# A change to a kernel

A Trainium2 kernel in Tile. Each change is traced through the code before it is run; then its result is given, and at the end why.

## The inputs

From the reference program:

~~~python
D_MODEL = 1024
BATCH = 1
SEQ = 256
DEPTH = 2
MEM_LEN = 256
D_RG = 1024
RG_BLOCKS = 4
RG_BLOCK = D_RG // RG_BLOCKS
RG_C = 8.0
CONV_W = 4
D_ML = 1024
ML_HEADS = 4
ML_HEAD_DIM = D_ML // ML_HEADS
ML_CHUNK = 128
D_XA = 1024
XA_HEADS = 4
XA_HEAD_DIM = D_XA // XA_HEADS
N_BRANCH = 3
N_IN = 2 * D_RG + 2 * D_ML + 2 * ML_HEADS + D_XA + N_BRANCH * D_MODEL
D_FF = 3584
N_EXPERTS = 8
TOP_K = 2
MOE_BLOCK = 128
N_DENSE = (DEPTH + 1) // 2
N_MOE = DEPTH // 2
EPS = 1e-6
kernel_name = "hybrid_rglru_mlstm_memxattn_moe"
~~~

The reference program's inputs, by name, type and shape:

~~~text
x: float32 [1, 256, 1024]
mem: float32 [1, 256, 1024]
norm_mix_g: float32 [2, 1024]
w_in: float32 [2, 1024, 8200]
conv_rg_w: float32 [2, 4, 1024]
conv_rg_b: float32 [2, 1024]
rg_w_a: float32 [2, 4, 256, 256]
rg_b_a: float32 [2, 1024]
rg_w_x: float32 [2, 4, 256, 256]
rg_b_x: float32 [2, 1024]
rg_lambda: float32 [2, 1024]
conv_ml_w: float32 [2, 4, 1024]
conv_ml_b: float32 [2, 1024]
ml_w_q: float32 [2, 4, 256, 256]
ml_w_k: float32 [2, 4, 256, 256]
ml_w_v: float32 [2, 4, 256, 256]
ml_b_i: float32 [2, 4]
ml_b_f: float32 [2, 4]
ml_norm_g: float32 [2, 1024]
mem_norm_g: float32 [2, 1024]
w_kv: float32 [2, 1024, 2048]
w_br_rg: float32 [2, 1024, 1024]
w_br_ml: float32 [2, 1024, 1024]
w_br_xa: float32 [2, 1024, 1024]
b_merge: float32 [2, 3072]
w_out: float32 [2, 1024, 1024]
norm_ffn_g: float32 [2, 1024]
ffn_w1: float32 [1, 1024, 3584]
ffn_w3: float32 [1, 1024, 3584]
ffn_w2: float32 [1, 3584, 1024]
router_w: float32 [1, 1024, 8]
router_b: float32 [1, 8]
moe_w1: float32 [1, 8, 1024, 3584]
moe_w3: float32 [1, 8, 1024, 3584]
moe_w2: float32 [1, 8, 3584, 1024]
final_norm_g: float32 [1024]
~~~

## The kernel

This version passes the check below. Parts that the changes do not touch are left out, as marked.

~~~python
from contextlib import ExitStack
import concourse.bass as bass
import concourse.tile as tile
from concourse import mybir
from concourse._compat import with_exitstack
F32 = mybir.dt.float32
F32R = mybir.dt.float32r
I32 = mybir.dt.int32
U32 = mybir.dt.uint32
AF = mybir.ActivationFunctionType
OP = mybir.AluOpType
AX = mybir.AxisListType
P = 128
T = 256
D = 1024
KB = D // P
L = 2
H = 4
HD = 256
FF = 3584
NF = FF // 512
NE = 8
EPS = 1e-6
BIG = 1.0e4
RAWS = 6
PARTS = 5
PAD = 128
WS_AT = (16, 48)
WM_AT = (0, 0)
EVERY = 3
AHEAD = ((1, 0, 0), (3, 0, 0), (1, 0, 1), (3, 0, 1), (2, 0, 0))
PER = 160
(V_NORM, V_RGW, V_RGB, V_BA, V_BX, V_LAM, V_MLW, V_MLB, V_MLG, V_MEMG, V_BM, V_FFN) = (
    0, 8, 40, 48, 56, 64, 72, 104, 112, 120, 128, 152)
V_FIN = L * PER
V_BI = V_FIN + 8
V_RB = V_BI + 8 * L
NV = V_RB + NE
C_ID, C_TS, C_TI, C_MB, C_IO = 0, 128, 256, 384, 512
NC_ = C_IO + T
S_Q, S_U, S_AX, S_AY, S_G, S_K, S_BR, S_OUT = 0, 2, 4, 6, 8, 14, 16, 22
@with_exitstack
def trunk(ctx, tc, xT, memT, vecs, consts, lin, linm, gif, bdw, rtw, f1, f3, f2, e1, e3, e2, out):
    nc = tc.nc
    cp = ctx.enter_context(tc.tile_pool(name="cp", bufs=1))
    up = ctx.enter_context(tc.tile_pool(name="up", bufs=10))
    wp = ctx.enter_context(tc.tile_pool(name="wp", bufs=2))
    gp = ctx.enter_context(tc.tile_pool(name="gp", bufs=2))
    sp = ctx.enter_context(tc.tile_pool(name="sp", bufs=2))
    pp = ctx.enter_context(tc.tile_pool(name="pp", bufs=4, space=bass.MemoryType.PSUM))
    seq = [0]
    st = None
    def nm(s):
        seq[0] += 1
        return f"{s}{seq[0]}"
    def view(t, shape, at):
        size = 1
        for n in shape[1:]:
            size *= n
        t = t[:, at:at + size]
        n = [0, 0] + list(shape[2:])
        if len(shape) == 3:
            return t.rearrange("p (a b) -> p a b", b=n[2])
        if len(shape) == 4:
            return t.rearrange("p (a c b) -> p a c b", c=n[2], b=n[3])
        return t
    def unit(dt=F32, shape=(P, KB, T), name="u"):
        return up.tile(list(shape), dt, tag="u", name=nm(name))
    def bank(tag="mm"):
        return pp.tile([P, 512], F32, tag=tag, name=nm(tag))
    def small(shape, tag, dt=F32, bufs=2):
        return sp.tile(list(shape), dt, tag=tag, name=nm(tag), bufs=bufs)
    def scr(shape, dt=F32):
        return small(shape, "t2", dt, bufs=3)
    act = nc.scalar.activation
    dve = nc.vector
    stt = nc.vector.scalar_tensor_tensor
    vec = cp.tile([P, NV], F32, name="vec")
    con = cp.tile([P, NC_], F32, name="con")
    x = cp.tile([P, KB, T], F32, name="x")
    ident = con[:, C_ID:C_ID + P]
    ones = cp.tile([P, P], F32, name="ones")
    def lcol(l, off, b):
        return vec[:, l * PER + off + b:l * PER + off + b + 1]
    def mm(o, lhsT, rhs, start, stop, **kw):
        nc.tensor.matmul(o, lhsT, rhs, start=start, stop=stop, **kw)
    def transpose(o, i):
        n = i.shape[0]
        nc.tensor.transpose(o, i, con[0:n, C_ID:C_ID + n])
    def passes(o, wh, wl, xh, xl, first, last, **kw):
        mm(o, wh, xh, first, False, **kw)
        mm(o, wh, xl, False, False, **kw)
        mm(o, wl, xh, False, last, **kw)
    def split(hi, lo, src):
        act(hi, src, AF.Copy)
        dve.tensor_sub(lo, src, hi.bitcast(F32))
    def wload(src):
        halves = []
        for hf in range(2):
            raw = wp.tile(list(src.shape)[1:], F32, tag="raw", name=nm("raw"), bufs=RAWS)
            nc.sync.dma_start(raw, src[hf])
            halves.append(raw)
        return halves
    def half(shape, tag, at):
        return view(wp.tile([P, 1024 + PAD], F32R, tag=tag, name=nm(tag), bufs=PARTS), shape, at)
    def wsplit(src, at):
        shape = list(src.shape)
        hi, lo = half(shape, "whi", at[0]), half(shape, "wlo", at[1])
        split(hi, lo, src)
        return hi, lo
    def gated(shape):
        return [gp.tile(list(shape), F32R, tag=tag, name=nm(tag), bufs=2) for tag in ("gh_", "gl_")]
    def ws_half(raw, xh, xl, ps):
        for h in range(2):
            wh, wl = wsplit(raw[:, h * 4:(h + 1) * 4], WS_AT)
            for j in range(2):
                for k in range(4):
                    kk = h * 4 + k
                    passes(ps[:, j * T:(j + 1) * T], wh[:, k, j * P:(j + 1) * P], wl[:, k, j * P:(j + 1) * P],
                           xh[:, kk], xl[:, kk], kk == 0 and j == 0, kk == KB - 1, skip_group_check=True)
    def ws_slab(src, xh, xl, done):
        raw = wload(src)
        for hf in range(2):
            ps = bank()
            ws_half(raw[hf], xh, xl, ps)
            done(hf * 2, ps)
    def wm_slab(src, xh, xl, done):
        raw = wload(src)
        pss = [bank(), bank()]
        for q in range(4):
            wh, wl = wsplit(raw[q // 2][:, (q % 2) * 2:(q % 2 + 1) * 2], WM_AT)
            for t in range(2):
                for k in range(2):
                    kk = q * 2 + k
                    passes(pss[t], xh[:, kk, t * P:(t + 1) * P], xl[:, kk, t * P:(t + 1) * P], wh[:, k], wl[:, k],
                           kk == 0, kk == KB - 1)
        for t in range(2):
            done(t, pss[t])
    def recip_sqrt(o, src, scale, shape):
        s = scr(shape)
        act(s, src, AF.Sqrt, bias=eps, scale=scale)
        dve.reciprocal(o, s)
    def rstd_of(src):
        sq = unit(name="sq")
        ps = bank("ax")
        for b in range(0, KB, 2):
            act(sq[:, b:b + 2], src[:, b:b + 2], AF.Square)
            dve.tensor_add(sq[:, b], sq[:, b], sq[:, b + 1])
            mm(ps[:, :T], ones, sq[:, b], b == 0, b == KB - 2)
        r = small((P, T), "rstd", bufs=1)
        recip_sqrt(r, ps[:, :T], 1.0 / D, (P, T))
        return r
    def norm_split(src, gcol):
        r = rstd_of(src)
        hi = unit(F32R, name="nh")
        lo = unit(F32R, name="nl")
        for b in range(KB):
            t = small((P, T), "nt", bufs=2)
            stt(t, src[:, b], gcol(b), r, op0=OP.mult, op1=OP.mult)
            split(hi[:, b], lo[:, b], t)
        return hi, lo
    def log1p(o, t, shape, tag):
        a = small(shape, tag + "a")
        s = small(shape, tag + "s")
        s2 = small(shape, tag + "q")
# ... lines 166 to 170 left out
        for c in (15.0, 13.0, 11.0, 9.0, 7.0, 5.0, 3.0):
            stt(a, a, 1.0 / c, s2, op0=OP.add, op1=OP.mult)
        stt(o, a, 1.0, s, op0=OP.add, op1=OP.mult)
        dve.tensor_scalar_mul(o, o, 2.0)
    def mem_load(l):
        m = unit(name="mem")
        for b in range(0, KB, 4):
            nc.sync.dma_start(m[:, b:b + 4], memT[:, b:b + 4])
        return m
    def mem_split(l, m):
# ... lines 181 to 183 left out
        ps = bank("ax")
        for b in range(0, KB, 2):
            act(sq[:, b:b + 2], m[:, b:b + 2], AF.Square)
            for k in (b, b + 1):
                dve.tensor_scalar_mul(m[:, k], m[:, k], lcol(l, V_MEMG, k))
            split(mh[:, b:b + 2], ml[:, b:b + 2], m[:, b:b + 2])
            dve.tensor_add(sq[:, b], sq[:, b], sq[:, b + 1])
            mm(ps[:, :T], ones, sq[:, b], b == 0, b == KB - 2)
        r = small((P, T), "mrstd", bufs=1)
        recip_sqrt(r, ps[:, :T], 1.0 / D, (P, T))
        kT = unit(name="kT")
        v = unit(shape=(P, 2, D), name="v")
        rt = small((P, 2), "mrt", bufs=1)
        return mh, ml, r, rt, sq, kT, v
    def kv_slab(l, st, i):
        mh, ml, r, rt, sq, kT, v = st
        if i < 2:
            def done(b, ps):
                for j in range(2):
                    dve.tensor_mul(kT[:, i * 4 + b + j], ps[:, j * T:(j + 1) * T], r)
            ws_slab(lin[l, S_K + i], mh, ml, done)
            if i == 1:
                ps = bank("ax")
                for t in range(2):
                    for b in range(0, KB, 2):
                        mm(ps[:, t:t + 1], sq[:, b, t * P:(t + 1) * P], ones[:, 0:1], b == 0, b == KB - 2)
                recip_sqrt(rt, ps[:, 0:2], 1.0 / D, (P, 2))
        else:
            s = slice((i - 2) * 512, (i - 1) * 512)
            wm_slab(linm[l, i], mh, ml, lambda t, ps: act(v[:, t, s], ps, AF.Copy, scale=rt[:, t:t + 1]))
    def to_unit(dst, base):
        return lambda b, ps: act(dst[:, base + b:base + b + 2], ps.rearrange("p (b t) -> p b t", b=2), AF.Copy)
    def attention(l, kT, v, q, yh, yl):
        for h in range(H):
            ps = bank("ax")
# ... lines 219 to 245 left out
    def conv(dst, src, l, wo, bo):
        for b in range(KB):
            act(dst[:, b], src[:, b], AF.Identity, bias=lcol(l, bo, b), scale=lcol(l, wo + 24, b))
            for k in (2, 1, 0):
                s = 3 - k
                stt(dst[:, b, s:], src[:, b, :T - s], lcol(l, wo + 8 * k, b), dst[:, b, s:], op0=OP.mult, op1=OP.add)
    def bd_load(i, l):
        raw = wp.tile([P, 4, 2, 256], F32, tag="raw", name=nm("raw"), bufs=RAWS)
        nc.sync.dma_start(raw, bdw[l, i])
        return raw
    def pair(src):
        hi, lo = gated((P, 2, T))
        split(hi, lo, src)
        return hi, lo
    def bd_cm(w, g, s):
        ps = bank("ax")
        for j in range(2):
            c = slice(j * P, (j + 1) * P)
            for ib in range(2):
                passes(ps[:, j * T:(j + 1) * T], w[0][:, g, ib, c], w[1][:, g, ib, c], s[0][:, ib], s[1][:, ib],
                       ib == 0, ib == 1)
        return ps
    def bd_tm(ps, w, g, s, t, j):
        tk = slice(t * P, (t + 1) * P)
        for ib in range(2):
            passes(ps[:, j * 256:(j + 1) * 256], s[0][:, ib, tk], s[1][:, ib, tk], w[0][:, g, ib], w[1][:, g, ib],
                   ib == 0, ib == 1)
    def rg_a(l):
        lam = vec[:, l * PER + V_LAM:l * PER + V_LAM + 8]
        n = small((P, 8), "lmn")
        t = small((P, 8), "lmt")
        o = small((P, 8), "lmo")
        stt(n, lam, -1.0, lam, op0=OP.mult, op1=OP.max)
        act(t, n, AF.Exp, scale=-1.0)
        log1p(o, t, (P, 8), "lp")
        dve.tensor_scalar(n, lam, -1.0, 0.0, op0=OP.mult, op1=OP.max)
        dve.tensor_add(o, o, n)
        dve.tensor_scalar_mul(o, o, 8.0)
        return o
    def rglru(l, ax):
# ... lines 286 to 303 left out
        act(a, r, AF.Exp, scale=-1.0)
# ... lines 305 to 313 left out
        return xc
    def rg_out(l, xc, ay, yh, yl):
        for s in (slice(0, 4), slice(4, 8)):
            dve.tensor_mul(xc[:, s], xc[:, s], ay[:, s])
            split(yh[:, s], yl[:, s], xc[:, s])
    def mlstm(l, u, zps, o, yh, yl):
# ... lines 320 to 330 left out
        act(t, n, AF.Exp, scale=-1.0)
        log1p(ls, t, (P, 2, H), "lz")
        stt(ls, zf, 0.0, ls, op0=OP.min, op1=OP.subtract)
# ... lines 334 to 345 left out
        M = small((4, 256), "zM", bufs=1)
# ... lines 347 to 354 left out
        pt = bank("ax")
# ... lines 356 to 361 left out
        act(em, em, AF.Exp, scale=-1.0)
# ... lines 363 to 385 left out
        raw = bd_load(4, l)
# ... lines 387 to 409 left out
        WT = []
        pden = bank("ax")
        for c in range(2):
# ... lines 413 to 416 left out
            E = scr((P, H, P))
# ... lines 418 to 469 left out
        for b in range(0, KB, 2):
# ... lines 471 to 474 left out
            for j in range(2):
                g = lcol(l, V_MLG, b + j)
                act(yh[:, b + j], ps[:, j * T:(j + 1) * T], AF.Copy, scale=g)
                stt(yl[:, b + j], ps[:, j * T:(j + 1) * T], g, yh[:, b + j].bitcast(F32), op0=OP.mult, op1=OP.subtract)
    def merge(l, br, hh, hl, yh, yl, mg, first):
        for s in range(2):
            rg = wload(lin[l, S_G + 2 * br + s])
# ... lines 482 to 497 left out
    def mixer(l, kv, hh, hl, before, after):
# ... lines 499 to 503 left out
        gh = half((P, KB, P), "whi", WS_AT[0])
        gl = half((P, KB, P), "wlo", WS_AT[1])
        nc.gpsimd.memset(gh.bitcast(F32), 0.0)
        nc.gpsimd.memset(gl.bitcast(F32), 0.0)
        split(gh[:, :, 0:8], gl[:, :, 0:8], gw)
        zps = bank("ax")
        for k in range(KB):
            passes(zps[:, :T], gh[:, k], gl[:, k], hh[:, k], hl[:, k], k == 0, k == KB - 1)
        zT = small((8, T), "zrw", bufs=1)
        dve.tensor_copy(zT, zps[0:8, :T])
# ... lines 514 to 517 left out
        for s in range(2):
            ws_slab(lin[l, S_Q + s], hh, hl, to_unit(q, 4 * s))
        xh = unit(F32R, name="xah")
        xl = unit(F32R, name="xal")
        attention(l, kv[0], kv[1], q, xh, xl)
        o = unit(shape=(P, 2, D), name="o")
        for s in range(2):
            wm_slab(linm[l, s], hh, hl, lambda t, ps: act(o[:, t, s * 512:(s + 1) * 512], ps, AF.Sigmoid))
        mh = unit(F32R, name="mlh")
        ml = unit(F32R, name="mll")
        mlstm(l, u, zps, o, mh, ml)
        ax = unit(name="ax")
        for s in range(2):
            ws_slab(lin[l, S_AX + s], hh, hl, to_unit(ax, 4 * s))
        xc = rglru(l, ax)
        ay = unit(name="ay")
        for s in range(2):
            ws_slab(lin[l, S_AY + s], hh, hl, lambda b, ps: act(
                ay[:, s * 4 + b:s * 4 + b + 2], ps.rearrange("p (b t) -> p b t", b=2), AF.Gelu_apprx_tanh))
        mg = unit(name="mg")
        merge(l, 2, hh, hl, xh, xl, mg, True)
        rh = unit(F32R, name="rgh")
        rl = unit(F32R, name="rgl")
        rg_out(l, xc, ay, rh, rl)
        merge(l, 1, hh, hl, mh, ml, mg, False)
        merge(l, 0, hh, hl, rh, rl, mg, False)
        if l == 0:
            nonlocal st
# ... lines 546 to 548 left out
        for b in range(0, KB, 2):
            split(gh_[:, b:b + 2], gl_[:, b:b + 2], mg[:, b:b + 2])
        before(mg)
        raws = [wload(lin[l, S_OUT + s]) for s in range(2)]
        for b in range(0, KB, 2):
            ps = bank()
# ... lines 555 to 557 left out
    def ffn(l, hh, hl):
        ys = [bank("ax") for _ in range(4)]
        def second(c, gs):
            raw = wload(f2[c])
            for j in range(4):
                wh, wl = wsplit(raw[j // 2][:, j % 2], WS_AT)
                gh, gl = gs[j // 2]
                for d in range(KB):
                    o = ys[d // 2][:, (d % 2) * T:(d % 2 + 1) * T]
                    passes(o, wh[:, d * P:(d + 1) * P], wl[:, d * P:(d + 1) * P], gh[:, j % 2], gl[:, j % 2],
                           c == 0 and j == 0 and d % 2 == 0, c == NF - 1 and j == 3, skip_group_check=True)
        pend = None
        for c in range(NF):
            r1 = wload(f1[c])
            r3 = wload(f3[c])
            gs = []
            for hf in range(2):
                p1 = bank()
                ws_half(r1[hf], hh, hl, p1)
                s1 = scr((P, 512))
                act(s1, p1, AF.Silu)
                p3 = bank()
                ws_half(r3[hf], hh, hl, p3)
                dve.tensor_mul(s1, s1, p3)
                gh, gl = gated((P, 2, T))
                split(gh, gl, s1.rearrange("p (b t) -> p b t", b=2))
                gs.append((gh, gl))
            if pend is not None:
                second(*pend)
            pend = (c, gs)
        second(*pend)
        for d in range(0, KB, 2):
            dve.tensor_add(x[:, d:d + 2], x[:, d:d + 2], ys[d // 2].rearrange("p (b t) -> p b t", b=2))
    def moe_in(l):
        rw = small((P, KB, NE), "gw", bufs=1)
        nc.scalar.dma_start(rw, rtw)
        for b in range(KB):
            dve.tensor_scalar_mul(rw[:, b], rw[:, b], lcol(l, V_FFN, b))
# ... lines 596 to 598 left out
        def after(b0):
            for b in (b0, b0 + 1):
                for t in range(2):
                    tk = slice(t * P, (t + 1) * P)
                    transpose(xt[t][b // 4][:, (b % 4) * P:(b % 4 + 1) * P], x[:, b, tk])
                    mm(pl[:, t * NE:(t + 1) * NE], x[:, b, tk], rw[:, b], b == 0 and t == 0, b == KB - 1,
                       skip_group_check=True)
            if b0 % 4 == 2:
                for t in range(2):
                    jk = scr((P, 512))
                    act(jk, xt[t][b0 // 4], AF.Square, accum_out=ss[:, t, b0 // 4:b0 // 4 + 1])
        return pl, xt, ss, after
    def moe(l, pl, xt, ss):
        count = [0]
        ahead = {}
        comb = []
        def eload(w, e, c, every):
            if (w, e, c) in ahead:
                return ahead.pop((w, e, c))
            src = (e1, e2, e3)[w - 1][e, c]
            halves = []
            for hf in range(2):
                count[0] += 1
                shape = list(src.shape)[1:]
                if count[0] % every == 0:
                    raw = unit(shape=shape, name="rawu")
                else:
                    raw = wp.tile(shape, F32, tag="raw", name=nm("raw"), bufs=RAWS)
                nc.sync.dma_start(raw, src[hf])
                halves.append(raw)
            return halves
        for key in AHEAD:
            ahead[key] = eload(*key, 2)
        dve.tensor_add(ss[:, :, 0], ss[:, :, 0], ss[:, :, 1])
        r = small((P, 2), "mr", bufs=1)
        recip_sqrt(r, ss[:, :, 0], 1.0 / D, (P, 2))
        lg = small((P, 2, NE), "lg", bufs=1)
        v8 = small((P, 2, 8), "v8", bufs=1)
        i8 = small((P, 2, 8), "i8", U32, bufs=1)
        fi = small((P, 2, 8), "fi", bufs=1)
        rb = vec[:, V_RB:V_RB + NE]
        for t in range(2):
            stt(lg[:, t], pl[:, t * NE:(t + 1) * NE], r[:, t:t + 1], rb, op0=OP.mult, op1=OP.add)
            dve.max(v8[:, t], lg[:, t])
            dve.max_index(i8[:, t], v8[:, t], lg[:, t])
        dve.tensor_copy(fi, i8)
        mask = small((P, 2, NE), "mk", bufs=1)
        ge = small((P, 2, NE), "ge", bufs=1)
        o1 = small((P, 2, NE), "o1", bufs=1)
        io = con[:, C_IO:C_IO + NE]
        for t in range(2):
            dve.tensor_scalar(mask[:, t], io, fi[:, t, 0:1], None, op0=OP.is_equal)
            dve.tensor_scalar(o1[:, t], io, fi[:, t, 1:2], None, op0=OP.is_equal)
        dve.tensor_add(mask, mask, o1)
        pc = bank()
        ts_ = con[:, C_TS:C_TS + P]
        mm(pc[:, 0:16], ts_, mask.rearrange("p t e -> p (t e)"), True, False, skip_group_check=True)
        mm(pc[:, 8:16], ones, mask[:, 0], False, True, skip_group_check=True)
        pm = small((P, 2, NE), "pm", bufs=1)
        stt(pm, pc[:, 0:16].rearrange("p (t e) -> p t e", t=2), 1.0, mask, op0=OP.add, op1=OP.mult)
        dve.tensor_scalar_add(pm, pm, -1.0)
        hth = unit(F32R, (P, 2, D), "hth")
        htl = unit(F32R, (P, 2, D), "htl")
        for t in range(2):
            for g in range(2):
                o = slice(g * 512, (g + 1) * 512)
                act(hth[:, t, o], xt[t][g], AF.Copy, scale=r[:, t:t + 1])
                stt(htl[:, t, o], xt[t][g], r[:, t:t + 1], hth[:, t, o].bitcast(F32), op0=OP.mult, op1=OP.subtract)
        gt = small((P, 2, 2), "gt", bufs=1)
        gd = small((P, 2, 1), "gd", bufs=1)
# ... lines 669 to 673 left out
        for t in range(2):
            dve.tensor_sub(ge[:, t], mask[:, t], o1[:, t])
            dve.tensor_scalar_mul(ge[:, t], ge[:, t], gt[:, t, 0:1])
            stt(ge[:, t], o1[:, t], gt[:, t, 1:2], ge[:, t], op0=OP.mult, op1=OP.add)
        def select(sel, e, t, base):
            dve.tensor_scalar(sel, con[:, C_IO + base:C_IO + base + P], pm[:, t, e:e + 1], None, op0=OP.is_equal)
        def counts():
            pc = bank()
            for t in range(2):
                mm(pc[:, 0:8], ones, mask[:, t], t == 0, t == 1)
            cnt = small((P, 16), "cnt", bufs=1)
            cnti = small((P, 16), "cnti", I32, bufs=1)
            dve.tensor_copy(cnt[:, 0:8], pc[:, 0:8])
            dve.tensor_reduce(cnt[:, 8:9], cnt[:, 0:8], op=OP.max, axis=AX.X)
            dve.tensor_copy(cnti[:, 0:9], cnt[:, 0:9])
            return cnti
        def gather(pr):
            sel = scr((P, 2, 2, P), F32R)
            for t in range(2):
                for j in range(2):
                    select(sel[:, t, j], 2 * pr + j, t, 0)
            xh = unit(F32R, (P, KB, 256), "Xh")
            xl = unit(F32R, (P, KB, 256), "Xl")
            for b in range(0, KB, 2):
                ps = bank()
                for j in range(2):
                    o = ps[:, j * 256:(j + 1) * 256]
                    for n, src in enumerate((hth, htl)):
                        for t in range(2):
                            mm(o, src[:, t, (b + j) * P:(b + j + 1) * P], sel[:, t].rearrange("p e c -> p (e c)"),
                               n == 0 and t == 0, n == 1 and t == 1)
                for j in range(2):
                    o = ps[:, j * 256:(j + 1) * 256]
                    g = lcol(l, V_FFN, b + j)
                    act(xh[:, b + j], o, AF.Copy, scale=g)
                    stt(xl[:, b + j], o, g, xh[:, b + j].bitcast(F32), op0=OP.mult, op1=OP.subtract)
            return xh, xl, sel
        def scatter(pr, sel):
            sT = small((P, 2, T), "selT", F32R, bufs=1)
            gs = small((P, 2), "gs")
            ps = bank()
            pg = bank()
            for j in range(2):
                for t in range(2):
                    transpose(ps[:, j * T + t * P:j * T + (t + 1) * P], sel[:, t, j].bitcast(F32))
                for t in range(2):
                    mm(pg[:, j:j + 1], sel[:, t, j].bitcast(F32), ge[:, t, 2 * pr + j:2 * pr + j + 1], t == 0, t == 1)
            act(sT, ps.rearrange("p (e t) -> p e t", e=2), AF.Copy)
            dve.tensor_copy(gs, pg[:, 0:2])
            return sT, gs
        def wm(raw, xh, xl, cs, ps):
            for q in range(4):
                wh, wl = wsplit(raw[q // 2][:, (q % 2) * 2:(q % 2 + 1) * 2], WM_AT)
                for k in range(2):
                    kk = q * 2 + k
                    passes(ps, xh[:, kk, cs], xl[:, kk, cs], wh[:, k], wl[:, k], kk == 0, kk == KB - 1)
        def second(e, c, gT, ys, sc):
            raw = eload(2, e, c, EVERY)
            gh, gl = gT
            for j in range(4):
                wh, wl = wsplit(raw[j // 2][:, j % 2], WM_AT)
                for n in range(2):
                    passes(ys[n], gh[:, j], gl[:, j], wh[:, n * 512:(n + 1) * 512], wl[:, n * 512:(n + 1) * 512],
                           c == 0 and j == 0, c == NF - 1 and j == 3)
            if c == NF - 1:
                comb.append((e, ys, sc))
        def combine(e, ys, sc):
            sT, gs = sc
            yu = unit(F32R, (P, 2, 2, 512))
            yh, yl = yu[:, 0], yu[:, 1]
            for n in range(2):
                yg = scr((P, 512))
                dve.tensor_scalar_mul(yg, ys[n], gs[:, e % 2:e % 2 + 1])
                split(yh[:, n], yl[:, n], yg)
            for d in range(0, KB, 2):
                ps = bank()
                for j in range(2):
                    n, q = divmod(d + j, 4)
                    o = ps[:, j * T:(j + 1) * T]
                    mm(o, yl[:, n, q * P:(q + 1) * P], sT[:, e % 2], True, False)
                    mm(o, yh[:, n, q * P:(q + 1) * P], sT[:, e % 2], False, True)
                dve.tensor_add(x[:, d:d + 2], x[:, d:d + 2], ps.rearrange("p (b t) -> p b t", b=2))
        pend = sc = None
        X = gather(0)
        for e in range(NE):
            if e % 2 == 0 and e:
                X = Xn
            xh, xl, sel = X
            cs = slice((e % 2) * P, (e % 2 + 1) * P)
            ys = None
            for c in range(NF):
                r1 = eload(1, e, c, EVERY)
                r3 = eload(3, e, c, EVERY)
                p1 = bank()
                wm(r1, xh, xl, cs, p1)
                s1 = scr((P, 512))
                act(s1, p1, AF.Silu)
                p3 = bank()
                wm(r3, xh, xl, cs, p3)
                dve.tensor_mul(s1, s1, p3)
                if pend is not None:
                    second(*pend)
                if c == 1 and comb:
                    combine(*comb.pop())
                if c == 0:
                    ys = [bank("ax"), bank("ax")]
                if c == 2 and e % 2 == 0:
                    sc = scatter(e // 2, sel)
                if c == 4 and e % 2 == 1 and e < NE - 1:
                    Xn = gather(e // 2 + 1)
                if c == 2 and e == 0:
                    cnti = counts()
                pt = bank()
                for j in range(4):
                    transpose(pt[:, j * P:(j + 1) * P], s1[:, j * P:(j + 1) * P])
                gh, gl = gated((P, 4, P))
                split(gh, gl, pt.rearrange("p (j c) -> p j c", j=4))
                pend = (e, c, (gh, gl), ys, sc)
        second(*pend)
        combine(*comb.pop())
        def overflow(e):
            s2 = scr((P, 2, P), F32R)
            for t in range(2):
                select(s2[:, t], e, t, P)
            x2 = unit(shape=(P, KB, P))
            for b in range(0, KB, 4):
                ps = bank("ax")
                for j in range(4):
                    o = ps[:, j * P:(j + 1) * P]
                    for n, src in enumerate((hth, htl)):
                        for t in range(2):
                            mm(o, src[:, t, (b + j) * P:(b + j + 1) * P], s2[:, t], n == 0 and t == 0, n == 1 and t == 1)
                for j in range(4):
                    dve.tensor_scalar_mul(x2[:, b + j], ps[:, j * P:(j + 1) * P], lcol(l, V_FFN, b + j))
            s2T = scr((P, T))
            ps = bank("ax")
            for t in range(2):
                transpose(ps[:, t * P:(t + 1) * P], s2[:, t].bitcast(F32))
            for t in range(2):
                mm(ps[:, T:T + 1], s2[:, t].bitcast(F32), ge[:, t, e:e + 1], t == 0, t == 1)
            g2 = small((P, 1), "g2", bufs=1)
            dve.tensor_copy(s2T, ps[:, 0:T])
            dve.tensor_copy(g2, ps[:, T:T + 1])
            ys = [bank("ax"), bank("ax")]
            for c in range(NF):
                r1 = wload(e1[e, c])
                r3 = wload(e3[e, c])
                r2 = wload(e2[e, c])
                p1 = bank()
                p3 = bank()
                for raw, o in ((r1, p1), (r3, p3)):
                    for k in range(KB):
                        mm(o, x2[:, k], raw[k // 4][:, k % 4], k == 0, k == KB - 1)
                s1 = scr((P, 512))
                act(s1, p1, AF.Silu)
                dve.tensor_mul(s1, s1, p3)
                pt = bank()
                for j in range(4):
                    transpose(pt[:, j * P:(j + 1) * P], s1[:, j * P:(j + 1) * P])
                gT = scr((P, 4, P))
                dve.tensor_copy(gT, pt.rearrange("p (j c) -> p j c", j=4))
                for j in range(4):
                    for n in range(2):
                        mm(ys[n], gT[:, j], r2[j // 2][:, j % 2, n * 512:(n + 1) * 512], c == 0 and j == 0, c == NF - 1 and j == 3)
            yo = unit(shape=(P, D))
            for n in range(2):
                dve.tensor_scalar_mul(yo[:, n * 512:(n + 1) * 512], ys[n], g2)
            for d in range(0, KB, 2):
                ps = bank()
                for j in range(2):
                    mm(ps[:, j * T:(j + 1) * T], yo[:, (d + j) * P:(d + j + 1) * P], s2T, True, True)
                dve.tensor_add(x[:, d:d + 2], x[:, d:d + 2], ps.rearrange("p (b t) -> p b t", b=2))
        mx = nc.values_load(cnti[0:1, 8:9], min_val=0, max_val=T)
        with tc.If(mx > P):
            for e in range(NE):
                ce = nc.values_load(cnti[0:1, e:e + 1], min_val=0, max_val=T)
                with tc.If(ce > P):
                    overflow(e)
    eps = sp.tile([P, PAD], F32, name="eps", tag="eps", bufs=1)[:, 0:1]
    dve.memset(eps, EPS)
    dve.memset(ones, 1.0)
    nc.sync.dma_start(vec, vecs)
    m = mem_load(0)
    st = mem_split(0, m)
    kv_slab(0, st, 0)
    nc.sync.dma_start(x, xT)
    nc.sync.dma_start(con, consts)
    hh, hl = norm_split(x, lambda b: lcol(0, V_NORM, b))
    for i in range(1, 4):
        kv_slab(0, st, i)
    kv = st[5:]
    for l in range(L):
        if l == 1:
            hh, hl = norm_split(x, lambda b: lcol(l, V_NORM, b))
            kv_slab(1, st, 2)
            kv_slab(1, st, 3)
        if l == 0:
            mixer(l, kv, hh, hl, lambda mg: None, lambda b: None)
        else:
            hold = []
            def before(mg):
                warm = small((P, 2), "warm", bufs=1)
                act(warm, mg[:, 0, 0:2], AF.Sqrt, bias=eps, scale=0.0)
                hold.extend(moe_in(1))
            mixer(l, kv, hh, hl, before, lambda b: hold[3](b))
        if l == 0:
            hh, hl = norm_split(x, lambda b: lcol(0, V_FFN, b))
            kv_slab(1, st, 0)
            kv_slab(1, st, 1)
            ffn(0, hh, hl)
            kv = st[5:]
        else:
            moe(1, *hold[:3])
    y = unit(name="y")
    r = rstd_of(x)
    for b in range(KB):
        stt(y[:, b], x[:, b], vec[:, V_FIN + b:V_FIN + b + 1], r, op0=OP.mult, op1=OP.mult)
        if b % 2:
            (nc.sync if b % 4 == 1 else nc.scalar).dma_start(out[:, b - 1:b + 1], y[:, b - 1:b + 1])
_SHAPE = (1, T, D)
def _lay(inputs):
    import numpy as np
    a = {k: np.asarray(v) for k, v in inputs.items()}
    f = np.float32
    def cm(m):
        return np.ascontiguousarray(m.T.reshape(KB, P, -1).transpose(1, 0, 2))
    def cols(v):
        return v.reshape(-1, P).T
    def ws(w):
        n = w.shape[1] // 512
        return w.reshape(KB, P, n, 2, 256).transpose(2, 3, 1, 0, 4)
    def wm(w):
        n = w.shape[1] // 512
        return w.reshape(2, 4, P, n, 512).transpose(3, 0, 2, 1, 4)
    def wd(w):
        n = w.shape[0] // 512
        return w.reshape(n, 2, 2, P, D).transpose(0, 1, 3, 2, 4)
    vs = []
    for l in range(L):
        for k in ("norm_mix_g", "conv_rg_w", "conv_rg_b", "rg_b_a", "rg_b_x", "rg_lambda", "conv_ml_w", "conv_ml_b",
                  "ml_norm_g", "mem_norm_g", "b_merge", "norm_ffn_g"):
            vs.append(cols(a[k][l].reshape(-1)))
    vs.append(cols(a["final_norm_g"]))
    rows = [x for l in range(L) for x in (a["ml_b_i"][l], a["ml_b_f"][l])] + [a["router_b"][0]]
    vs.append(np.broadcast_to(np.concatenate(rows)[None], (P, 8 * L + NE)))
    vecs = np.ascontiguousarray(np.concatenate(vs, 1))
    i = np.arange(P)
    consts = np.concatenate([
        np.eye(P, dtype=f), (i[:, None] < i[None]).astype(f), (i[:, None] <= i[None]).astype(f),
        np.where(i[:, None] <= i[None], 0.0, BIG).astype(f), np.broadcast_to(np.arange(T, dtype=f)[None], (P, T))], 1)
    lin, linm, gif, bdw = [], [], [], []
    for l in range(L):
        w, kv = a["w_in"][l], a["w_kv"][l]
        lin.append(np.concatenate([ws(m) for m in (
            w[:, 4104:5128], w[:, 2048:3072], w[:, 0:1024], w[:, 1024:2048], w[:, 5128:8200], kv[:, :D],
            a["w_br_rg"][l], a["w_br_ml"][l], a["w_br_xa"][l], a["w_out"][l])], 0))
        linm.append(np.concatenate([wm(w[:, 3072:4096]), wm(kv[:, D:])], 0))
        gif.append(w[:, 4096:4104].reshape(KB, P, 8).transpose(1, 0, 2))
        bdw.append(np.stack([a[k][l].reshape(4, 2, P, 256).transpose(2, 0, 1, 3) for k in (
            "rg_w_a", "rg_w_x", "ml_w_q", "ml_w_k", "ml_w_v")]))
    c = np.ascontiguousarray
    return {
        "xT": cm(a["x"][0]), "memT": cm(a["mem"][0]), "vecs": vecs, "consts": c(consts), "lin": np.stack(lin),
        "linm": np.stack(linm), "gif": np.stack(gif), "bdw": np.stack(bdw),
        "rtw": c(a["router_w"][0].reshape(KB, P, NE).transpose(1, 0, 2)),
        "f1": c(ws(a["ffn_w1"][0])), "f3": c(ws(a["ffn_w3"][0])), "f2": c(wd(a["ffn_w2"][0])),
        "e1": np.stack([wm(m) for m in a["moe_w1"][0]]), "e3": np.stack([wm(m) for m in a["moe_w3"][0]]),
        "e2": np.stack([wd(m) for m in a["moe_w2"][0]]),
    }
def kernel(**inputs):
    import numpy as np
    import concourse.bacc as bacc
    from concourse.bass_utils import run_bass_kernel_spmd
    arrays = _lay(inputs)
    nc = bacc.Bacc("TRN2", target_bir_lowering=False, num_devices=1, dynamic_dma_scratch_size=8192)
    args = [nc.dram_tensor(k, v.shape, mybir.dt.from_np(v.dtype), kind="ExternalInput").ap() for k, v in arrays.items()]
    args.append(nc.dram_tensor("out", (P, KB, T), F32, kind="ExternalOutput").ap())
    with tile.TileContext(nc) as tc:
        trunk(tc, *args)
    r = run_bass_kernel_spmd(nc, [arrays], core_ids=[0])
    y = np.asarray(r.results[0]["out"])
    return np.ascontiguousarray(y.transpose(1, 0, 2).reshape(D, T).T).reshape(_SHAPE)
~~~

## The check

Each version is built for the chip and then run in the instruction-level simulator with its race detector on. The run must end, and the outputs must be finite and agree with the reference within bounds. A version can fail by a data race, a semaphore race, a deadlock, NaN or inf, wrong values, a read of memory that it has not written, or a refusal by the build. The simulator fills memory that was never written with NaN and refuses most reads of bytes that still belong to an earlier tile. Tile gives a tile its slot at its first write; tiles of one tag take their slots in the order in which the code first writes them, while other ready work may be reordered; a deadlock over slots is found when the kernel is built. The race detector takes semaphore waits and drains, with what follows from them, as order. Queue order serves between TensorE's matmuls and transposes, except in the row-tile case below; on another engine it does not order a compute instruction's write after an earlier compute instruction's read, whatever the distance. It also counts as data races, when nothing orders them, two engines on one PSUM bank and 32-partition quadrant, reads included; two matmuls from different row tiles of one tiling mode into one bank and quadrant; and two Pool instructions in which different Q7 cores both read or both write the same 16 partitions, the cores being counted from each operand's start partition. A wait on an engine's compute instruction covers its earlier compute instructions. Most reads of SBUF or PSUM bytes last written under another tensor's name are refused, padding included.

## Change 1, to the kernel above

~~~diff
--- before.py
+++ after.py
@@ -40,7 +40,7 @@
 NC_ = C_IO + T
 S_Q, S_U, S_AX, S_AY, S_G, S_K, S_BR, S_OUT = 0, 2, 4, 6, 8, 14, 16, 22
 @with_exitstack
-def trunk(ctx, tc, xT, memT, vecs, consts, lin, linm, gif, bdw, rtw, f1, f3, f2, e1, e3, e2, out):
+def trunk(ctx, tc, xT, memT, vecs, consts, lin, linm, gif, bdw, rtw, f1, f3, f2, e1, e3, e2, fing, out):
     nc = tc.nc
     cp = ctx.enter_context(tc.tile_pool(name="cp", bufs=1))
     up = ctx.enter_context(tc.tile_pool(name="up", bufs=10))
@@ -80,6 +80,7 @@
     x = cp.tile([P, KB, T], F32, name="x")
     ident = con[:, C_ID:C_ID + P]
     ones = cp.tile([P, P], F32, name="ones")
+    gfin = cp.tile([P, D], F32, name="gfin")
     def lcol(l, off, b):
         return vec[:, l * PER + off + b:l * PER + off + b + 1]
     def mm(o, lhsT, rhs, start, stop, **kw):
@@ -629,6 +630,7 @@
             return halves
         for key in AHEAD:
             ahead[key] = eload(*key, 2)
+        nc.scalar.dma_start(gfin, fing)
         dve.tensor_add(ss[:, :, 0], ss[:, :, 0], ss[:, :, 1])
         r = small((P, 2), "mr", bufs=1)
         recip_sqrt(r, ss[:, :, 0], 1.0 / D, (P, 2))
@@ -737,14 +739,17 @@
                            c == 0 and j == 0, c == NF - 1 and j == 3)
             if c == NF - 1:
                 comb.append((e, ys, sc))
+        def gated_split(e, ys, gs):
+            yu = unit(F32R, (P, 2, 2, 512))
+            yh, yl = yu[:, 0], yu[:, 1]
+            g = gs[:, e % 2:e % 2 + 1]
+            for n in range(2):
+                act(yh[:, n], ys[n], AF.Copy, scale=g)
+                stt(yl[:, n], ys[n], g, yh[:, n].bitcast(F32), op0=OP.mult, op1=OP.subtract)
+            return yh, yl
         def combine(e, ys, sc):
             sT, gs = sc
-            yu = unit(F32R, (P, 2, 2, 512))
-            yh, yl = yu[:, 0], yu[:, 1]
-            for n in range(2):
-                yg = scr((P, 512))
-                dve.tensor_scalar_mul(yg, ys[n], gs[:, e % 2:e % 2 + 1])
-                split(yh[:, n], yl[:, n], yg)
+            yh, yl = gated_split(e, ys, gs)
             for d in range(0, KB, 2):
                 ps = bank()
                 for j in range(2):
@@ -753,6 +758,90 @@
                     mm(o, yl[:, n, q * P:(q + 1) * P], sT[:, e % 2], True, False)
                     mm(o, yh[:, n, q * P:(q + 1) * P], sT[:, e % 2], False, True)
                 dve.tensor_add(x[:, d:d + 2], x[:, d:d + 2], ps.rearrange("p (b t) -> p b t", b=2))
+        def tokens(t, tag):
+            accs = [bank(tag), bank(tag)]
+            for b in range(KB):
+                transpose(accs[b // 4][:, (b % 4) * P:(b % 4 + 1) * P], x[:, b, t * P:(t + 1) * P])
+            return accs
+        def last(e, ys, sc, accs):
+            sT, gs = sc
+            yh, yl = gated_split(e, ys, gs)
+            fs = small((P, 2, 2), "mss", bufs=1)
+            for n in range(2):
+                for y in (yh, yl):
+                    for t in range(2):
+                        mm(accs[t][n], sT[:, e % 2, t * P:(t + 1) * P], y[:, n], False, y is yl, skip_group_check=True)
+                for t in range(2):
+                    jk = scr((P, 512))
+                    act(jk, accs[t][n], AF.Square, accum_out=fs[:, t, n:n + 1])
+            y = unit(shape=(P, 2, D), name="y")
+            for t in range(2):
+                fr = small((P, 1), "fr")
+                dve.tensor_add(fr, fs[:, t, 0:1], fs[:, t, 1:2])
+                recip_sqrt(fr, fr, 1.0 / D, (P, 1))
+                for n in range(2):
+                    o = slice(n * 512, (n + 1) * 512)
+                    stt(y[:, t, o], accs[t][n], fr, gfin[:, o], op0=OP.mult, op1=OP.mult)
+                    (nc.sync if n == 0 else nc.scalar).dma_start(out[t, :, o], y[:, t, o])
+        def overflow(e):
+            s2 = scr((P, 2, P), F32R)
+            for t in range(2):
+                select(s2[:, t], e, t, P)
+            x2 = unit(shape=(P, KB, P))
+            for b in range(0, KB, 4):
+                ps = bank("ax")
+                for j in range(4):
+                    o = ps[:, j * P:(j + 1) * P]
+                    for n, src in enumerate((hth, htl)):
+                        for t in range(2):
+                            mm(o, src[:, t, (b + j) * P:(b + j + 1) * P], s2[:, t], n == 0 and t == 0, n == 1 and t == 1)
+                for j in range(4):
+                    dve.tensor_scalar_mul(x2[:, b + j], ps[:, j * P:(j + 1) * P], lcol(l, V_FFN, b + j))
+            s2T = scr((P, T))
+            ps = bank("ax")
+            for t in range(2):
+                transpose(ps[:, t * P:(t + 1) * P], s2[:, t].bitcast(F32))
+            for t in range(2):
+                mm(ps[:, T:T + 1], s2[:, t].bitcast(F32), ge[:, t, e:e + 1], t == 0, t == 1)
+            g2 = small((P, 1), "g2", bufs=1)
+            dve.tensor_copy(s2T, ps[:, 0:T])
+            dve.tensor_copy(g2, ps[:, T:T + 1])
+            ys = [bank("ax"), bank("ax")]
+            for c in range(NF):
+                r1 = wload(e1[e, c])
+                r3 = wload(e3[e, c])
+                r2 = wload(e2[e, c])
+                p1 = bank()
+                p3 = bank()
+                for raw, o in ((r1, p1), (r3, p3)):
+                    for k in range(KB):
+                        mm(o, x2[:, k], raw[k // 4][:, k % 4], k == 0, k == KB - 1)
+                s1 = scr((P, 512))
+                act(s1, p1, AF.Silu)
+                dve.tensor_mul(s1, s1, p3)
+                pt = bank()
+                for j in range(4):
+                    transpose(pt[:, j * P:(j + 1) * P], s1[:, j * P:(j + 1) * P])
+                gT = scr((P, 4, P))
+                dve.tensor_copy(gT, pt.rearrange("p (j c) -> p j c", j=4))
+                for j in range(4):
+                    for n in range(2):
+                        mm(ys[n], gT[:, j], r2[j // 2][:, j % 2, n * 512:(n + 1) * 512], c == 0 and j == 0, c == NF - 1 and j == 3)
+            yo = unit(shape=(P, D))
+            for n in range(2):
+                dve.tensor_scalar_mul(yo[:, n * 512:(n + 1) * 512], ys[n], g2)
+            for d in range(0, KB, 2):
+                ps = bank()
+                for j in range(2):
+                    mm(ps[:, j * T:(j + 1) * T], yo[:, (d + j) * P:(d + j + 1) * P], s2T, True, True)
+                dve.tensor_add(x[:, d:d + 2], x[:, d:d + 2], ps.rearrange("p (b t) -> p b t", b=2))
+        def rest():
+            mx = nc.values_load(cnti[0:1, 8:9], min_val=0, max_val=T)
+            with tc.If(mx > P):
+                for e in range(NE):
+                    ce = nc.values_load(cnti[0:1, e:e + 1], min_val=0, max_val=T)
+                    with tc.If(ce > P):
+                        overflow(e)
         pend = sc = None
         X = gather(0)
         for e in range(NE):
@@ -789,66 +878,11 @@
                 gh, gl = gated((P, 4, P))
                 split(gh, gl, pt.rearrange("p (j c) -> p j c", j=4))
                 pend = (e, c, (gh, gl), ys, sc)
+        rest()
+        warm = small((P, 2), "warm", bufs=1)
+        act(warm, s1[:, 0:2], AF.Sqrt, bias=eps, scale=0.0)
         second(*pend)
-        combine(*comb.pop())
-        def overflow(e):
-            s2 = scr((P, 2, P), F32R)
-            for t in range(2):
-                select(s2[:, t], e, t, P)
-            x2 = unit(shape=(P, KB, P))
-            for b in range(0, KB, 4):
-                ps = bank("ax")
-                for j in range(4):
-                    o = ps[:, j * P:(j + 1) * P]
-                    for n, src in enumerate((hth, htl)):
-                        for t in range(2):
-                            mm(o, src[:, t, (b + j) * P:(b + j + 1) * P], s2[:, t], n == 0 and t == 0, n == 1 and t == 1)
-                for j in range(4):
-                    dve.tensor_scalar_mul(x2[:, b + j], ps[:, j * P:(j + 1) * P], lcol(l, V_FFN, b + j))
-            s2T = scr((P, T))
-            ps = bank("ax")
-            for t in range(2):
-                transpose(ps[:, t * P:(t + 1) * P], s2[:, t].bitcast(F32))
-            for t in range(2):
-                mm(ps[:, T:T + 1], s2[:, t].bitcast(F32), ge[:, t, e:e + 1], t == 0, t == 1)
-            g2 = small((P, 1), "g2", bufs=1)
-            dve.tensor_copy(s2T, ps[:, 0:T])
-            dve.tensor_copy(g2, ps[:, T:T + 1])
-            ys = [bank("ax"), bank("ax")]
-            for c in range(NF):
-                r1 = wload(e1[e, c])
-                r3 = wload(e3[e, c])
-                r2 = wload(e2[e, c])
-                p1 = bank()
-                p3 = bank()
-                for raw, o in ((r1, p1), (r3, p3)):
-                    for k in range(KB):
-                        mm(o, x2[:, k], raw[k // 4][:, k % 4], k == 0, k == KB - 1)
-                s1 = scr((P, 512))
-                act(s1, p1, AF.Silu)
-                dve.tensor_mul(s1, s1, p3)
-                pt = bank()
-                for j in range(4):
-                    transpose(pt[:, j * P:(j + 1) * P], s1[:, j * P:(j + 1) * P])
-                gT = scr((P, 4, P))
-                dve.tensor_copy(gT, pt.rearrange("p (j c) -> p j c", j=4))
-                for j in range(4):
-                    for n in range(2):
-                        mm(ys[n], gT[:, j], r2[j // 2][:, j % 2, n * 512:(n + 1) * 512], c == 0 and j == 0, c == NF - 1 and j == 3)
-            yo = unit(shape=(P, D))
-            for n in range(2):
-                dve.tensor_scalar_mul(yo[:, n * 512:(n + 1) * 512], ys[n], g2)
-            for d in range(0, KB, 2):
-                ps = bank()
-                for j in range(2):
-                    mm(ps[:, j * T:(j + 1) * T], yo[:, (d + j) * P:(d + j + 1) * P], s2T, True, True)
-                dve.tensor_add(x[:, d:d + 2], x[:, d:d + 2], ps.rearrange("p (b t) -> p b t", b=2))
-        mx = nc.values_load(cnti[0:1, 8:9], min_val=0, max_val=T)
-        with tc.If(mx > P):
-            for e in range(NE):
-                ce = nc.values_load(cnti[0:1, e:e + 1], min_val=0, max_val=T)
-                with tc.If(ce > P):
-                    overflow(e)
+        last(*comb.pop(), (tokens(0,'ax'), tokens(1, "mm")))
     eps = sp.tile([P, PAD], F32, name="eps", tag="eps", bufs=1)[:, 0:1]
     dve.memset(eps, EPS)
     dve.memset(ones, 1.0)
@@ -884,12 +918,6 @@
             kv = st[5:]
         else:
             moe(1, *hold[:3])
-    y = unit(name="y")
-    r = rstd_of(x)
-    for b in range(KB):
-        stt(y[:, b], x[:, b], vec[:, V_FIN + b:V_FIN + b + 1], r, op0=OP.mult, op1=OP.mult)
-        if b % 2:
-            (nc.sync if b % 4 == 1 else nc.scalar).dma_start(out[:, b - 1:b + 1], y[:, b - 1:b + 1])
 _SHAPE = (1, T, D)
 def _lay(inputs):
     import numpy as np
@@ -939,17 +967,18 @@
         "f1": c(ws(a["ffn_w1"][0])), "f3": c(ws(a["ffn_w3"][0])), "f2": c(wd(a["ffn_w2"][0])),
         "e1": np.stack([wm(m) for m in a["moe_w1"][0]]), "e3": np.stack([wm(m) for m in a["moe_w3"][0]]),
         "e2": np.stack([wd(m) for m in a["moe_w2"][0]]),
+        "fing": c(np.broadcast_to(a["final_norm_g"][None], (P, D))),
     }
 def kernel(**inputs):
     import numpy as np
     import concourse.bacc as bacc
     from concourse.bass_utils import run_bass_kernel_spmd
     arrays = _lay(inputs)
-    nc = bacc.Bacc("TRN2", target_bir_lowering=False, num_devices=1, dynamic_dma_scratch_size=8192)
+    nc = bacc.Bacc("TRN2", target_bir_lowering=False, num_devices=1, dynamic_dma_scratch_size=2048)
     args = [nc.dram_tensor(k, v.shape, mybir.dt.from_np(v.dtype), kind="ExternalInput").ap() for k, v in arrays.items()]
-    args.append(nc.dram_tensor("out", (P, KB, T), F32, kind="ExternalOutput").ap())
+    args.append(nc.dram_tensor("out", (2, P, D), F32, kind="ExternalOutput").ap())
     with tile.TileContext(nc) as tc:
         trunk(tc, *args)
     r = run_bass_kernel_spmd(nc, [arrays], core_ids=[0])
     y = np.asarray(r.results[0]["out"])
-    return np.ascontiguousarray(y.transpose(1, 0, 2).reshape(D, T).T).reshape(_SHAPE)
+    return y.reshape(_SHAPE)
~~~

### Trace

1. The hunks, in order.
   - `trunk` gains `fing`; `gfin` [128, 1024] F32 joins pool `cp` (bufs=1).
   - `nc.scalar.dma_start(gfin, fing)` comes after the AHEAD loads.
   - `gated_split` replaces the `yg` scratch: ACT writes `yh`, DVE writes `yl`, both from PSUM `ys`.
   - `tokens(t, tag)` makes two banks of transposes of `x`; `last` adds the expert output onto them with start False, then takes squares, norm, `y` (tag "u") and the output DMAs. New tags: "fr"; "mss" is used here too.
   - `overflow` moves unchanged; its If goes into `rest()`, called before the last `second`; `warm` reads `s1` after it.
   - The tail with `rstd_of(x)` is removed; `out` becomes (2, 128, 1024); `fing` is added in `_lay`; DMA scratch goes from 8192 to 2048.

2. Space. `gfin` costs 4096 bytes per partition. The "fr" tag costs two small slots, "mss" at most one. `y` uses tag "u", whose slot is already 8 KiB: 2·1024·4 = 8192, equal to `KB*T*4`. The scratch parameter falls by 6144. `yg` was in tag "t2", whose maximum comes from other tiles. On these numbers growth does not exceed what is given back, if the scratch is counted per partition. No printed line issues a DMA from the GpSimd queue, so the smaller software descriptor ring is not pressed by one.

3. `gfin`: who writes it before the read? `fing` is `np.broadcast_to(final_norm_g[None], (P, D))`, made contiguous, shape (128, 1024). One DMA fills the whole tile under the name `gfin`; the only reads are `gfin[:, o]` in `last`, far later, and Tile's tracked dependency supplies the wait. Closed.

4. `gated_split`: `act(yh[:, n], ys[n], AF.Copy, scale=g)` and then `stt(yl[:, n], ys[n], g, yh[:, n].bitcast(F32), ...)`. `ys[n]` is the only PSUM tensor input of the stt; `yh` is in SBUF and `g` is a [128,1] scalar. Both engines read one bank, but the stt also reads ACT's `yh`, so that read-after-write orders them. The arithmetic is ys·g = yh + yl, as before. For e = 7, `gs[:, 1:2]` comes from `scatter(3, sel)` at e = 6, c = 2. Sound.

5. `rest()` before `second(*pend)`: is there a slot cycle? Outside the If, the last `s1` holds one of three "t2" slots until `warm`. Inside, `s2` takes one, `s2T` the other; `s2` is finished before `s2T` is copied, since `tensor_copy(s2T, ps[:, 0:T])` follows the transposes, and the two matmuls that read `s2` after them wait on nothing in "t2". The inner `s1` takes the slot of `s2`. `gT` then needs the slot of the inner `s1`: its copy reads `pt`, whose transposes are the last readers of that `s1`. So the slot comes free. In "ax", expert 7's `ys` holds 2 of 4; the single `ps` banks pass before the inner `ys` takes the other 2. "raw" asks for 6 and has 6, with e = 7, c = 6's r1 and r3 already consumed. No cycle.

6. Does moving `rest()` ahead of the last expert spoil `x`? Both are additions to the residual, and `tokens` is called after `rest()` and after `combine` of e = 6, so it reads the `x` holding all but the last contribution. `cnti` was written at e = 0, c = 2. `pend` survives in `gh_`/`gl_`, untouched by overflow.

7. PSUM at the end. `tokens(0,'ax')` takes 2 "ax" beside the two `ys` of expert 7: 4 of 4. `tokens(1, "mm")` takes 2 of 4 "mm". `last` allocates no further bank. Total 8 banks, no wait cycle.

8. Shapes in `last`. lhsT `sT[:, 1, t*128:(t+1)*128]` is [slot 128, token 128]; rhs `y[:, n]` is [128, 512]; the output is [token, 512 columns] = one bank. `accs[t][b // 4]` holds features b//4·512 onward, matching n. `out[t, :, o]` is [128, 512], and `y.reshape(1, 256, 1024)` restores token order. The stt with `fr` has one PSUM input. `fs` columns are each written by `accum_out` before the add. `recip_sqrt(fr, fr, ...)` passes through a scratch tile, so the in-place use is ordered. The layout is right.

9. Now the accumulation. The matmuls are `mm(accs[t][n], ..., False, y is yl, skip_group_check=True)`: neither sets first_mm. Whether they add to the transposed `x` therefore depends on the written bit of each column. What bits do the transposes leave? `tokens` issues four per bank through `nc.tensor.transpose(o, i, con[...])`, with no start argument. The passing code uses this helper as a complete, fresh write into reused banks (`pt`, `xt`, `ps` in scatter), where stale bits abound; with flag 0 an fp32 transpose would add to stale data there. That points to each transpose being its own group with first_mm set.

10. The Trainium skill (PSUM) states that first_mm clears the bits of the whole 2 KiB bank over the written quadrants, not only of the addressed columns, and leaves the data. It also says four transposes packed into one bank with that flag are fine because nothing accumulates. Here something does accumulate. By hand, bank `accs[0][0]`:
    - b = 0: all bits cleared, columns 0–127 written and set.
    - b = 1: all cleared, only 128–255 set; the data of 0–127 stays.
    - b = 2: only 256–383 set.
    - b = 3: only 384–511 set.
    
    The other three banks end the same way, with b = 7 last in the second of each pair.

11. First matmul of `last`, `y = yh`, columns 0–511, start False: columns 384–511 have the bit set and add to `x`. Columns 0–383 have it clear, so they are overwritten with the yh product and `x` is lost there. The second, `yl`, finds all bits set and adds. The final bank holds x + expert only in its last quarter and expert 7's contribution alone in the other three quarters.

12. Can anything close this? `skip_group_check=True` silences the group check and does not alter bits. ACT and DVE do not write these banks, and could not set bits. Queue order on TensorE makes the sequence certain. The later squares and norm then see a residual missing in 768 of 1024 features per token; for a token not routed to expert 7 those features are zero. `eps` and the surviving quarter keep the norm finite, so no NaN follows. The one unprinted point is the flag inside the transpose builder; a transpose that overwrote and set bits without clearing would make the addition whole.

13. Remaining places: `warm` reads the written `s1[:, 0:2]`, `eps` is set before `moe` runs, and the output DMAs read each `y` half after its stt. Neither adds a fault.

14. Weighing: slots, banks, operands and order all close. The bit clearing by four separate transposes per bank happens on every schedule and gives finite but wrong outputs. The forecast is wrong values, with doubt only over the transpose's flag.

Verdict before the run: it gives wrong values (chance of passing: 21 in 100).

### Result

The version deadlocked.

~~~text
DeadlockException: Deadlock detected!
Tile ax3580_20105 (needed by I-20085, BassTileConditionalBlock from kernel.py::840) is waiting for a slot of tag 'ax' of pool 'pp' (bufs=4); only 2 of that tag's slots are held (by ax3352_19155, ax3353_19156), but this control-flow block can't start until as many are free as its body uses.
If the tiles on a line above must be live at the same time, raise bufs= for their tag or give some of them another tag.
  line 980, in kernel: with tile.TileContext(nc) as tc:
~~~

## Trying a fix

The message says the conditional block needs `ax` tile ax3580 but cannot start: 2 of 4 `ax` slots are held, by ax3352 and ax3353, and fewer are free than its body uses. The two are expert 7's `ys`. The change calls `rest()` before `second(*pend)`, so `ys` still awaits its last matmuls and `gated_split`. `overflow` makes five `ax` banks: three `ps` and two `ys`. Step 5 counted peaks inside the block, not its entry condition. `warm`, traced after the block, likewise reads `s1`, one of three `t2` slots. The repair must drain `ys` first, yet run `overflow` before `tokens` reads `x`: hence `rest()` between `gated_split` and `tokens`, with `warm` reading `con`. Steps 9 to 11 name another slip, mended by one identity-matmul group per bank.

~~~diff
--- before.py
+++ after.py
@@ -762,9 +762,8 @@
             accs = [bank(tag), bank(tag)]
             for b in range(KB):
-                transpose(accs[b // 4][:, (b % 4) * P:(b % 4 + 1) * P], x[:, b, t * P:(t + 1) * P])
+                mm(accs[b // 4][:, (b % 4) * P:(b % 4 + 1) * P], x[:, b, t * P:(t + 1) * P], ident,
+                   b % 4 == 0, False, skip_group_check=True)
             return accs
-        def last(e, ys, sc, accs):
-            sT, gs = sc
-            yh, yl = gated_split(e, ys, gs)
+        def last(e, sT, yh, yl, accs):
             fs = small((P, 2, 2), "mss", bufs=1)
             for n in range(2):
@@ -879,9 +878,11 @@
                 split(gh, gl, pt.rearrange("p (j c) -> p j c", j=4))
                 pend = (e, c, (gh, gl), ys, sc)
+        second(*pend)
+        e, ys, sc = comb.pop()
+        yh, yl = gated_split(e, ys, sc[1])
         rest()
         warm = small((P, 2), "warm", bufs=1)
-        act(warm, s1[:, 0:2], AF.Sqrt, bias=eps, scale=0.0)
-        second(*pend)
-        last(*comb.pop(), (tokens(0,'ax'), tokens(1, "mm")))
+        act(warm, con[:, 0:2], AF.Sqrt, bias=eps, scale=0.0)
+        last(e, sc[0], yh, yl, (tokens(0, "ax"), tokens(1, "mm")))
     eps = sp.tile([P, PAD], F32, name="eps", tag="eps", bufs=1)[:, 0:1]
     dve.memset(eps, EPS)
~~~

At the block all four `ax`, four `mm` and three `t2` slots can drain, as in the passing kernel. New is `yu`, held with `hth` and `htl`: 3 of 10 `u` slots, against 2 before, and each `overflow` makes only two such tiles. The identity matmuls clear the bits once per bank, so all 512 columns keep `x` and then add. Remaining doubts are the block's count for `u`, the space total and fp32 rounding through the identity. Chance of passing: 82 in 100.

The patched version deadlocked.

~~~text
DeadlockException: Deadlock detected!
Tile u3590_20153 (needed by I-20134, BassTileConditionalBlock from kernel.py::839) is waiting for a slot of tag 'u' of pool 'up' (bufs=10); only 3 of that tag's slots are held (by hth1480_11417, htl1481_11418, u3588_20115), but this control-flow block can't start until as many are free as its body uses.
If the tiles on a line above must be live at the same time, raise bufs= for their tag or give some of them another tag.
  line 981, in kernel: with tile.TileContext(nc) as tc:
~~~

### A second try, on top of the first

The first cause held: no `ax` line is left. The patch fell short by holding a `u` tile across the block. The message now says u3590 waits at the same conditional block while 3 of 10 `u` slots are held, by hth1480, htl1481 and u3588. The first two are `hth` and `htl`, which `overflow` reads; u3588 is `yu`, written by `gated_split` before `rest()` and read after it. The passing kernel entered the block with two held and eight free, and seven are too few, so the forecast's two tiles per `overflow` undercounted. `yu` must leave tag `u` without new space. `gh_` and `gl_` have two slots each of 2048 bytes; `overflow` uses neither, and `second(*pend)` has consumed them. Four [128, 512] halves fit exactly. `combine` keeps `yu`.

~~~diff
--- before.py
+++ after.py
@@ -740,15 +740,15 @@
             if c == NF - 1:
                 comb.append((e, ys, sc))
-        def gated_split(e, ys, gs):
-            yu = unit(F32R, (P, 2, 2, 512))
-            yh, yl = yu[:, 0], yu[:, 1]
+        def gated_split(e, ys, gs, yh, yl):
             g = gs[:, e % 2:e % 2 + 1]
             for n in range(2):
-                act(yh[:, n], ys[n], AF.Copy, scale=g)
-                stt(yl[:, n], ys[n], g, yh[:, n].bitcast(F32), op0=OP.mult, op1=OP.subtract)
-            return yh, yl
+                act(yh[n], ys[n], AF.Copy, scale=g)
+                stt(yl[n], ys[n], g, yh[n].bitcast(F32), op0=OP.mult, op1=OP.subtract)
         def combine(e, ys, sc):
             sT, gs = sc
-            yh, yl = gated_split(e, ys, gs)
+            yu = unit(F32R, (P, 2, 2, 512))
+            yh = [yu[:, 0, n] for n in range(2)]
+            yl = [yu[:, 1, n] for n in range(2)]
+            gated_split(e, ys, gs, yh, yl)
             for d in range(0, KB, 2):
                 ps = bank()
@@ -756,6 +756,6 @@
                     n, q = divmod(d + j, 4)
                     o = ps[:, j * T:(j + 1) * T]
-                    mm(o, yl[:, n, q * P:(q + 1) * P], sT[:, e % 2], True, False)
-                    mm(o, yh[:, n, q * P:(q + 1) * P], sT[:, e % 2], False, True)
+                    mm(o, yl[n][:, q * P:(q + 1) * P], sT[:, e % 2], True, False)
+                    mm(o, yh[n][:, q * P:(q + 1) * P], sT[:, e % 2], False, True)
                 dve.tensor_add(x[:, d:d + 2], x[:, d:d + 2], ps.rearrange("p (b t) -> p b t", b=2))
         def tokens(t, tag):
@@ -770,5 +770,5 @@
                 for y in (yh, yl):
                     for t in range(2):
-                        mm(accs[t][n], sT[:, e % 2, t * P:(t + 1) * P], y[:, n], False, y is yl, skip_group_check=True)
+                        mm(accs[t][n], sT[:, e % 2, t * P:(t + 1) * P], y[n], False, y is yl, skip_group_check=True)
                 for t in range(2):
                     jk = scr((P, 512))
@@ -880,5 +880,6 @@
         second(*pend)
         e, ys, sc = comb.pop()
-        yh, yl = gated_split(e, ys, sc[1])
+        yh, yl = zip(*[gated((P, 512)) for _ in range(2)])
+        gated_split(e, ys, sc[1], yh, yl)
         rest()
         warm = small((P, 2), "warm", bufs=1)
~~~

Across the block `u` again holds only `hth` and `htl`, leaving the eight free slots with which the unchanged kernel built; `ax`, `mm`, `t2` and `raw` can drain as there. The four gated tiles fill both slots of `gh_` and of `gl_`, whose earlier readers lie in `second`, and nothing later asks for either tag. No space is added. What remains is anything the build had not reached: the space total, or values from the identity-matmul accumulation. Chance of passing: 85 in 100.

The patched version passed the check.

The pass confirms that the block can start with no `ys` and no `yu` held; the patched version was not run on a chip. The patch cures the fault, giving up the If's place ahead of the last `second`. "Undercounted" misplaces the slip: two `u` tiles per `overflow` is right, but that is not what the whole body, with its eight calls, needs free at its start. Seven free slots were too few and eight were enough; how the build arrives at that demand is not printed. No run tested the identity matmuls or `warm`'s new source alone, and none shows that `overflow` ran.

## Why change 1 failed

The rule, as the message puts it: this conditional block can't start until as many slots of a tag are free as its body uses; how the build counts that use is not printed. The unchanged kernel met it because the If came after `combine(*comb.pop())`: the last expert's `ys` had been read and `yu` consumed, and in tag "u" only `hth` and `htl` lived on. The exact demand for "ax" is not printed.

On a chip. The build stops while the instructions are being ordered, so no program exists and nothing reaches a chip.

The trace in hindsight. Step 5 failed: "In "ax", expert 7's `ys` holds 2 of 4; the single `ps` banks pass before the inner `ys` takes the other 2 ... No cycle." It handed out slots tile by tile, as in straight-line code, without asking whether `with tc.If(mx > P)` is scheduled as one unit that needs its whole demand free. The printed order showed the danger: `rest()` before the `second` and `last` that release `ys`. Step 6 asked about `x`, `cnti` and `pend`, not which slots the move left held. The first try repeated the slip in tag "u".

Steps 9 to 12 named a second fault, bits cleared by four separate transposes per bank. The build of the change ended before any value existed, and both tries replaced those transposes by identity matmuls. The pass shows that the replacement accumulates rightly, not that the transposes would have failed; step 9's start flag stays inferred. Step 14's "slots ... all close" is false.

To carry over. When a change moves a Tile conditional block ahead of code that releases pool tiles, or keeps a new tile live across the block, compare the slots still held for each tag with what the whole body needs at its start, not tile by tile.
